# A change to a kernel

A Trainium2 kernel in Tile for eight cores. Each change is traced through the code before it is run; then its result is given, and at the end why.

## The inputs

From the reference program:

~~~python
D_MODEL = 1024
BATCH = 1
SEQ = 1024
DEPTH = 2
DEC_BATCH = 1
DEC_SEQ = 512
PAST_LEN = 128
HEAD_DIM = 64
CONV_WIDTH = D_MODEL // 2
CONV_K = 3
SWA_HEADS = D_MODEL // 128
SWA_KV_HEADS = SWA_HEADS // 4
WINDOW = 128
AX_HEADS = D_MODEL // 128
AX_KV_HEADS = AX_HEADS // 4
DIFF_HEADS = D_MODEL // 256
MEM_HEADS = 4
N_MEM = 256
GRID_W = 64
Q_BLOCK = 128
ROPE_THETA = 10000.0
EPS = 1e-6
NEG = -1e30
SWA_Q = SWA_HEADS * HEAD_DIM
SWA_KV = SWA_KV_HEADS * HEAD_DIM
AX_Q = AX_HEADS * HEAD_DIM
AX_KV = AX_KV_HEADS * HEAD_DIM
DIFF_QK = 2 * DIFF_HEADS * HEAD_DIM
DIFF_V = DIFF_HEADS * 2 * HEAD_DIM
MEM_WIDTH = MEM_HEADS * HEAD_DIM
MIX_WIDTH = CONV_WIDTH + SWA_Q + MEM_WIDTH
EVEN_SPLITS = (CONV_WIDTH, CONV_WIDTH, CONV_WIDTH, SWA_Q, SWA_KV, SWA_KV, MEM_WIDTH, MIX_WIDTH)
ODD_SPLITS = (AX_Q, AX_KV, AX_KV, DIFF_QK, DIFF_QK, DIFF_V, MEM_WIDTH, MIX_WIDTH)
IN_WIDTH = sum(EVEN_SPLITS)
N_EVEN = (DEPTH + 1) // 2
N_ODD = DEPTH // 2
_drawn_inputs = setup_float32
def setup_float32(seed: int = 0) -> dict:
    key = jax.random.key(0)
    ks = jax.random.split(key, 18)
    f32 = jnp.float32
    nrm = lambda k, shp, sc: jax.random.normal(k, shp, f32) * sc
    gain = lambda k, shp: 1.0 + 0.02 * jax.random.normal(k, shp, f32)
    return {
        'x_prompt': nrm(ks[0], (BATCH, SEQ, D_MODEL), 1.0),
        'x_sample': nrm(ks[1], (DEC_BATCH, DEC_SEQ, D_MODEL), 1.0),
        'mem_prompt': nrm(ks[2], (BATCH, N_MEM, D_MODEL), 1.0),
        'mem_sample': nrm(ks[3], (DEC_BATCH, N_MEM, D_MODEL), 1.0),
        'norm_g': gain(ks[4], (DEPTH, D_MODEL)),
        'w_in': nrm(ks[5], (DEPTH, D_MODEL, IN_WIDTH), D_MODEL ** -0.5),
        'w_out': nrm(ks[6], (DEPTH, MIX_WIDTH, D_MODEL), MIX_WIDTH ** -0.5),
        'mem_norm_g': gain(ks[7], (DEPTH, D_MODEL)),
        'w_mem_kv': nrm(ks[8], (DEPTH, D_MODEL, 2 * MEM_WIDTH), D_MODEL ** -0.5),
        'mem_qk_g': gain(ks[9], (DEPTH, 2, HEAD_DIM)),
        'conv_w': nrm(ks[10], (N_EVEN, CONV_K, CONV_WIDTH), CONV_K ** -0.5),
        'swa_qk_g': gain(ks[11], (N_EVEN, 2, HEAD_DIM)),
        'swa_sink': nrm(ks[12], (N_EVEN, SWA_HEADS), 0.5),
        'ax_qk_g': gain(ks[13], (N_ODD, 2, HEAD_DIM)),
        'diff_qk_g': gain(ks[14], (N_ODD, 2, HEAD_DIM)),
        'diff_lambda': nrm(ks[15], (N_ODD, 4, HEAD_DIM), 0.1),
        'diff_subln_g': gain(ks[16], (N_ODD, 2 * HEAD_DIM)),
    }
def setup_float32(seed=0):
    import zlib
    import numpy as np
    out = dict(_drawn_inputs(seed))
    spreads = {}
    factors = {'norm_g': 3.167,
     'mem_norm_g': 8.0,
     'mem_qk_g': 8.0,
     'swa_qk_g': 8.0,
     'swa_sink': 8.0,
     'ax_qk_g': 8.0,
     'diff_qk_g': 8.0,
     'diff_subln_g': 8.0}
    for name, (base, spread) in spreads.items():
        noise = np.random.default_rng([zlib.crc32(name.encode()), seed]).standard_normal(out[name].shape)
        drawn = base * np.exp(spread * noise) if base else spread * noise
        out[name] = __import__('jax').numpy.asarray(drawn.astype(out[name].dtype))
    for name, factor in factors.items():
        out[name] = (out[name] * factor).astype(out[name].dtype)
    return out
def setup_inputs():
    return {k: jnp.asarray(v).astype(jnp.bfloat16) for k, v in setup_float32(0).items()}
~~~

## The kernel

This version passes the check below. Parts that the changes do not touch are left out, as marked.

~~~python
import math
import ml_dtypes
import numpy as np
import concourse.bass as bass
from concourse import mybir, replica_groups as rg
from concourse.libnrt import PhysicalAddress
BF = mybir.dt.bfloat16
HF = mybir.dt.float16
F32 = mybir.dt.float32
AF = mybir.ActivationFunctionType
ALU = mybir.AluOpType
AX = mybir.AxisListType
GROUPS = [list(range(8))]
EPS = 1e-6
# ... lines 15 to 46 left out
        ps = np.arange(64) + 64 * c
# ... lines 48 to 75 left out
def kernel(tc, ins, outs):
    nc = tc.nc
    PE, V, S, G, SY = nc.tensor, nc.vector, nc.scalar, nc.gpsimd, nc.sync
# ... lines 79 to 85 left out
    with ExitStack() as es:
        cst = es.enter_context(tc.tile_pool(name="cst", bufs=1))
# ... lines 88 to 94 left out
        psS = pses.enter_context(tc.tile_pool(name="psS", bufs=2, space=bass.MemoryType.PSUM))
        psO = pses.enter_context(tc.tile_pool(name="psO", bufs=1, space=bass.MemoryType.PSUM))
        def pA(shape=(128, 512), dt=F32):
            return psA.tile(list(shape), dt, name="pA", tag="pA")
        def pG(shape=(128, 512), dt=F32):
            return psG.tile(list(shape), dt, name="pG", tag="pG")
# ... lines 101 to 118 left out
        S.dma_start(out=GrA[16:32, :], in_=ins["norm_g"][:, :].rearrange("l (k p) -> (l k) p", p=128))
        S.dma_start(out=GrA[32:48, :], in_=ins["mem_norm_g"][:, :].rearrange("l (k p) -> (l k) p", p=128))
# ... lines 121 to 136 left out
        def loadw(name, l, c0, c1, after=None):
# ... lines 138 to 169 left out
        def gains(Gr, key, cols):
            gT = pA((128, 64), BF)
# ... lines 172 to 196 left out
        def norm_rows(X, n, nm_, fl=None):
# ... lines 198 to 208 left out
            t = pA((128, 8, 128), HF)
# ... lines 210 to 232 left out
        def mm8(ps, lhsT, rhs, n=8):
# ... lines 234 to 261 left out
        qst = psO.tile([128, 32], F32, name="qst", tag="O")
# ... lines 263 to 274 left out
        def q_gemm(pr):
            ps = pG((128, 2, 196))
# ... lines 277 to 291 left out
        def q_out(pr, t1, t2):
            rp = pA((128, 2, 196))
# ... lines 294 to 318 left out
        mqT = [cst.tile([128, 2, 128], HF if l == 0 else BF, name=f"mqT{l}") for l in range(2)]
        mqbd = [cst.tile([128, 2, 128], HF if l == 0 else BF, name=f"mqbd{l}") for l in range(2)]
        def mq_evac(l, ps, st, pc, sc):
            n = ps.shape[2]
            G.memset(mqbd[l][:], 0.0)
            sq = wk.tile([128, 2, 196], BF, name="sq", tag="sq")
            S.activation(sq[:, :, 0:n], ps, AF.Square)
            S.copy(mqT[l][:], ps[:, :, pc])
            for g in range(2):
                h = slice(64 * g, 64 * g + 64)
                V.tensor_copy(mqbd[l][h, :, 64 * g:64 * g + 64], ps[h, :, sc])
            for i in range(2):
                head_stats(st, sq[:, i, 0:n], 16 + 2 * i, pc, sc)
        ps = pG((128, 2, 196))
        mq_block(ps, wkv0, 256, hr, 196)
        mq_evac(0, ps, qst, P0, S0)
# ... lines 335 to 350 left out
        own = pG((128, 196))
# ... lines 352 to 358 left out
        hal = pG()
# ... lines 360 to 365 left out
        kst = pA((128, 12))
# ... lines 367 to 369 left out
        _, khi, klo = rstd_hilo(kst[:, 0:12], 12, 128, 1.0 / 64, EPS, "k0")
        for c0, c1, ts_ in ((0, 384, (0, 1, 2)), (384, 704, (3, 4, 5))):
# ... lines 372 to 376 left out
            rp = pA()
            PE.matmul(rp[:, 0:w], lhsT=ident, rhs=t1[:, 0:w], start=True, stop=False)
            PE.matmul(rp[:, 0:w], lhsT=perm1, rhs=t2[:, 0:w], start=False, stop=True)
            bc = pA()
# ... lines 381 to 390 left out
        for half in range(2):
            ps = pG((128, 3, 128))
# ... lines 393 to 446 left out
        G_ = (slice(0, 64), slice(64, 128))
# ... lines 448 to 471 left out
        def mem_k():
            mkp = pG((128, 4, 64))
# ... lines 474 to 479 left out
        def mem_v():
            mvp = pG((128, 256))
# ... lines 482 to 484 left out
            mst = pA((64, 8))
# ... lines 486 to 488 left out
        def mem_send():
            mhi, mlo = mem_rs
            mbc = pA((128, 4, 64))
            for i in range(4):
                bcast_mm(mbc[:, i, :], mhi, mlo, 2 * i, 2, 64)
            for l in range(2):
                V.scalar_tensor_tensor(msend[:, l * 128:l * 128 + 128], mkr[:, 2 * l:2 * l + 2, :].rearrange("p a b -> p (a b)"),
                                       gqk[:, l:l + 1], mbc[:, 2 * l:2 * l + 2, :].rearrange("p a b -> p (a b)"), ALU.mult, ALU.mult)
            with tc.collective(replica_groups=GROUPS, shared_outs=[mall[:]], sems=1) as cc:
                inc = cc.remote_dma_broadcast_einops(mall[:], msend[:], remote_sem=cc.sems[0], repeat="R p f -> S p R f")
                cc.wait_inc(cc.sems[0], inc, acquire=[mall[:]])
            for l in range(2):
                for b in range(2):
                    for r in range(4):
                        G.tensor_copy(MV[32 * r:32 * r + 32, l, b, :, :],
                                      mall[64 * l + 32 * b:64 * l + 32 * b + 32, r:r + 5:4, 256:512])
                if l == 0:
                    wo[0] = cst.tile([128, 10, 1024], BF, name="wo", tag="wo")
                    G.tensor_copy(wo[0][:, :, 0:1], mall[:, 0, 0:10].unsqueeze(2))
            load_wo(0)
        def gated(l, dst_t, rows, src, zsl, tok):
            V.tensor_tensor(yT[l][rows, dst_t, tok], src, zs[l][rows, dst_t, zsl], ALU.mult)
        def swa_prompt(u):
            P = wk.tile([128, 4, 384], HF, name="P", tag="P")
            sm, bias = small(4, "sum"), small(4, "bias")
            for jj in range(2):
                j = 2 * u + jj
                sp = [psS.tile([128, 512], F32, name="S", tag="S") for _ in range(2)]
                for g in range(2):
                    PE.matmul(sp[g][:, 0:384], lhsT=qT0[G_[g], j, :], rhs=kT0[G_[g], 0:384], start=True, stop=True)
                softmax_masked([sp[g][:, 0:384] for g in range(2)], P, 384, scl0[:, 2 * j:2 * j + 2], 2 * jj, sl["mp"], nskj[:, j, :], bias, sm)
                yield
            sink_sums(sm, bias, skj[:, 2 * u:2 * u + 2, :])
            D = diags(sm, 4)
            yield
            yield from swa_pv(P, D, [(i, 128 * i, 128) for i in range(3)],
                              lambda O, g: gated(0, slice(4 + 2 * u, 6 + 2 * u), G_[g], O[G_[g], :].rearrange("p (a b c) -> p a b c", a=2, b=2)[:, :, g, :],
                                                 P0, slice(0, 128)))
        def swa_sample():
            P = wk.tile([128, 4, 384], HF, name="P", tag="P")
            sm, bias = small(4, "sum"), small(4, "bias")
            for jj in range(2):
                sp = [psS.tile([128, 512], F32, name="S", tag="S") for _ in range(2)]
                for i in range(2):
                    PE.matmul(sp[i][:, 0:320], lhsT=qbd0[:, 2 * jj + i, :], rhs=kT0[:, 384:704], start=True, stop=True)
                softmax_masked([t[:, 0:320] for t in sp], P, 320, scl0[:, 20 + 2 * jj:22 + 2 * jj], 2 * jj, sl["ms"],
                               nsks[:, 2 * jj:2 * jj + 2], bias, sm)
                yield
            sink_sums(sm, bias, sks[:])
            D = diags(sm, 4)
            yield
            yield from swa_pv(P, D, [(3, 0, 128), (4, 128, 64), (5, 192, 128)],
                              lambda O, g: gated(0, slice(4, 8), G_[g], O[G_[g], :].rearrange("p (a b c) -> p a b c", a=4, b=2)[:, :, g, :],
                                                 S0, slice(128, 192)))
        def swa_pv(P, D, tiles, fin):
            O, PTs = None, []
            for i in range(4):
                if i < 3:
                    vt, a0, n = tiles[i]
                    T = pA((128, 4, 128))
                    for s_ in range(4):
                        PE.matmul(T[0:n, s_, :], lhsT=P[:, s_, a0:a0 + n], rhs=D[:, s_, :], start=True, stop=True)
                    PT = wk.tile([128, 4, 128], HF, name="PT", tag="PT", bufs=3)
                    evac(PT[0:n], T[0:n])
                    PTs.append(PT)
                if i:
                    if O is None:
                        O = psO.tile([128, 512], F32, name="O", tag="O")
                    vt, a0, n = tiles[i - 1]
                    PE.matmul(O[:, :], lhsT=v0[0:n, vt, :], rhs=PTs[i - 1][0:n].rearrange("p a b -> p (a b)"), start=(i == 1), stop=(i == 3))
                if i == 3:
                    for g in range(2):
                        fin(O, g)
                yield
        def mem_prompt(l, scl, zp):
# ... lines 564 to 570 stand in the diff
                for g in range(2):
                    s_ = 2 * t_ + g
                    softmax(sp[g][:, 0:256], P[:, s_, 0:256], 256, scl[:, 16 + s_:17 + s_], s_, nmax, bias, sm)
                yield
            D = diags(sm, 4)
            yield
            PTs = []
            for kt in range(2):
                T = pA((128, 4, 128))
                for s_ in range(4):
                    PE.matmul(T[:, s_, :], lhsT=P[:, s_, 128 * kt:128 * kt + 128], rhs=D[:, s_, :], start=True, stop=True)
                PT = wk.tile([128, 4, 128], HF, name="PT", tag="PT", bufs=3)
                (evac if l == 0 else S.copy)(PT[:], T[:])
                PTs.append(PT)
                yield
            O = psO.tile([128, 2, 2, 128], F32, name="O", tag="O") if l == 0 else pG((128, 2, 2, 128))
            for t_ in range(2):
                for kt in range(2):
                    PE.matmul(O[:, t_, :, :], lhsT=MV[:, l, 0, kt, 128 * t_:128 * t_ + 128], rhs=PTs[kt][:, 2 * t_:2 * t_ + 2, :],
                              start=(kt == 0), stop=(kt == 1))
            for g in range(2):
                gated(l, slice(8, 10), G_[g], O[G_[g], :, g, :], zp, slice(0, 128))
        def mem_sample(l, scl, zq):
            P = wk.tile([128, 4, 384], HF, name="P", tag="P")
            nmax, sm, bias = small(4, "nmax"), small(4, "sum"), small(4, "bias")
            for t_ in range(2):
                sp = psS.tile([128, 512], F32, name="S", tag="S") if l == 0 else pG()
                PE.matmul(sp[:, 0:256], lhsT=mqbd[l][:, t_, :],
                          rhs=mall[:, :, l * 128 + t_ * 64 + 32:l * 128 + t_ * 64 + 64], start=True, stop=True)
                softmax(sp[:, 0:256], P[:, t_, 0:256], 256, scl[:, 28 + t_:29 + t_], t_, nmax, bias, sm)
            yield
            D = diags(sm, 2)
            yield
            T = pA((128, 2, 2, 128))
            for kt in range(2):
                for s_ in range(2):
                    PE.matmul(T[:, kt, s_, :], lhsT=P[:, s_, 128 * kt:128 * kt + 128], rhs=D[:, s_, :], start=True, stop=True)
            PT = wk.tile([128, 4, 128], HF, name="PT", tag="PT", bufs=3)
            (evac if l == 0 else S.copy)(PT[:], T[:].rearrange("p a b c -> p (a b) c"))
            yield
            O = psO.tile([128, 2, 2, 64], F32, name="O", tag="O") if l == 0 else pG((128, 2, 2, 64))
            for t_ in range(2):
                for kt in range(2):
                    PE.matmul(O[:, t_, :, :], lhsT=MV[:, l, 1, kt, 128 * t_:128 * t_ + 128], rhs=PT[:, 2 * kt + t_, :],
                              start=(kt == 0), stop=(kt == 1))
            for g in range(2):
                gated(l, slice(8, 10), G_[g], O[G_[g], :, g, :], zq, slice(128, 192))
        wz0c = loadw("w_in", 0, 3584, 3840)
        wgc = loadw("w_in", 0, 512, 1024)
        whc = loadw("w_in", 0, 1024, 1536)
        wgb = loadw("w_in", 0, 0, 512)
        def z0_tiles(tiles, w, paired, c0):
            ps = pG((128, 2, 196))
            for i in range(2):
                c = tiles[i] - c0
                if paired:
                    mm8p(ps[:, i, :], w, c, hr)
                else:
                    mm8(ps[:, i, :], lambda k: w[:, k, 128 * c:128 * c + 128], hr)
                if i == 1:
                    z_tile(0, ps, 196, list(tiles))
                yield
        def conv(u):
            def gemm(w):
                ps = pG((128, 2, 196))
                for i in range(2):
                    t_ = 2 * u + i
                    mm8(ps[:, i, :], lambda k: w[:, k, 128 * t_:128 * t_ + 128], hr)
                    if i == 0:
                        yield
                return ps
            gcp = yield from gemm(wgc)
            gcs = early.tile([128, 2, 196], F32, name="gcs", tag="gcs", bufs=1)
# ... lines 644 to 675 left out
        def wo0_first(u):
            wo0[u] = ps = pG((128, 2, 192))
# ... lines 678 to 701 left out
        with tc.manual_schedule(engines={mybir.EngineType.PE}):
# ... lines 703 to 706 left out
            for si, st in enumerate(order):
                next(st, None)
                for _ in range(2 if si < 3 else 1):
                    next(fl, None)
            for st in (d, e, fl):
                for _ in st:
# ... lines 713 to 735 left out
        xst = psO.tile([128, 2], F32, name="xst", tag="O")
# ... lines 737 to 754 left out
        e64 = cst.tile([128, 2], F32, name="e64")
        V.tensor_scalar(e1[:], ev[:], EPS, None, ALU.mult)
        V.tensor_scalar(e64[:], ev[:], 64 * EPS, None, ALU.mult)
# ... lines 758 to 764 left out
        one = late.tile([128, 128], BF, name="one")
        G.memset(one[:], 1.0)
        VA, VD = 130, 129
# ... lines 768 to 772 left out
        PP, SS = slice(0, 128), slice(128, 192)
        def rstd_rows(st, a, eps2):
            v = wk.tile([128, 2, 16], F32, name="rv", tag="rv", bufs=2)
            for i in range(2):
                V.tensor_scalar(v[:, i, :], st[:, i, 0:16], a, eps2[:, i:i + 1], ALU.mult, ALU.add)
            r = wk.tile([128, 2, 16], F32, name="rr", tag="rr", bufs=2)
            pow_neg_half(r[:].rearrange("p a b -> p (a b)"), v[:].rearrange("p a b -> p (a b)"), 32)
            hl = wk.tile([128, 2, 2, 16], BF, name="hl", tag="hl", bufs=2)
            V.tensor_copy(hl[:, :, 0, :], r[:])
            V.tensor_tensor(hl[:, :, 1, :], r[:], hl[:, :, 0, :], ALU.subtract)
            tp = pA((32, 192), BF)
            PE.transpose(tp[:, 0:128], hl[:, 0, :, :].rearrange("p a b -> p (a b)"), ident)
            PE.transpose(tp[:, 128:192], hl[0:64, 1, :, :].rearrange("p a b -> p (a b)"), ident[0:64, 0:64])
            sT = wk.tile([32, 192], BF, name="sT", tag="sT", bufs=2)
            S.copy(sT[:], tp[:, :])
            return sT
        def tok_stats(st, sq, t_):
            PE.matmul(st[:, 0, 2 * t_:2 * t_ + 2], lhsT=sq[:, PP], rhs=ind, start=True, stop=True)
            PE.matmul(st[0:64, 1, 2 * t_:2 * t_ + 2], lhsT=sq[:, SS], rhs=ind, start=True, stop=True)
        def rope_raw(raw, m, tabs, pm):
# ... lines 793 to 797 left out
            rp = pA((128, 2, 192))
# ... lines 799 to 803 left out
        def rope_scale(dst, rps, m, sT, t0):
            bc = pA((128, 2, 192))
# ... lines 806 to 808 left out
        kstat = psO.tile([128, 2, 16], F32, name="kstat", tag="O")
        V.memset(kstat[:], 64.0)
        kb1 = late.tile([128, 5, 192], BF, name="kb1")
        krs = []
        for grp in ((0,), (1, 2), (3, 4)):
            ps = pG((128, 2, 192))
            m = len(grp)
            for i, t_ in enumerate(grp):
                if t_ == 0:
                    mm8(ps[:, i, :], lambda k: wkv1[:, k, 0:128], hr1)
                else:
                    mm8(ps[:, i, :], lambda k: wdk1[:, k, 128 * (t_ - 1):128 * t_], hr1)
            t0 = grp[0]
            S.copy(kb1[:, t0:t0 + m, :], ps[:, 0:m, :])
            sq = wk.tile([128, 2, 196], BF, name="sq", tag="sq")
            S.activation(sq[:, 0:m, 0:192], ps[:, 0:m, :], AF.Square)
            for i, t_ in enumerate(grp):
                tok_stats(kstat, sq[:, i, 0:192], t_)
            krs.append(rope_raw(kb1[:, t0:t0 + m, :], m, rkx if t0 == 0 else rkd, perm2 if t0 == 0 else perm1))
        ksT = rstd_rows(kstat, 1.0 / 64, e1)
        vp = vvs[:, 0:VW]
        G.memset(vp[:, 0:VA].rearrange("p (g d) -> p g d", d=65)[:, :, 64:65], 1.0)
        G.memset(vp[:, VA:VW].rearrange("p (g d) -> p g d", d=VD)[:, :, 128:129], 1.0)
        ps = pG()
        for k in range(8):
            PE.matmul(ps[:, 0:128], lhsT=hp[:, k, 0:128], rhs=wkv1[:, k, 128:256], start=(k == 0), stop=(k == 7))
        for k in range(8):
            PE.matmul(ps[:, 128:512], lhsT=hp[:, k, 0:128], rhs=wdv1[:, k, 0:384], start=(k == 0), stop=(k == 7))
        S.activation(vp[:, 0:VA].rearrange("p (g d) -> p g d", d=65)[:, :, 0:64], ps[:, 0:128].rearrange("p (g d) -> p g d", d=64),
                     AF.Copy, scale=rx[:, 0:1])
        S.activation(vp[:, VA:VA + 3 * VD].rearrange("p (g d) -> p g d", d=VD)[:, :, 0:128],
                     ps[:, 128:512].rearrange("p (g d) -> p g d", d=128), AF.Copy, scale=rx[:, 0:1])
        ps = pG()
        for k in range(8):
            PE.matmul(ps[:, 0:128], lhsT=hp[:, k, 0:128], rhs=wdv1[:, k, 384:512], start=(k == 0), stop=(k == 7))
        S.activation(vp[:, VA + 3 * VD:VA + 3 * VD + 128], ps[:, 0:128], AF.Copy, scale=rx[:, 0:1])
        ps = pG((128, 320))
        for k in range(8):
            PE.matmul(ps[0:64, 0:128], lhsT=hp[:, k, 128:192], rhs=wkv1[:, k, 128:256], start=(k == 0), stop=(k == 7))
        for k in range(8):
            PE.matmul(ps[0:64, 128:320], lhsT=hp[:, k, 128:192], rhs=wdv1[:, k, 0:192], start=(k == 0), stop=(k == 7))
        for k in range(8):
            PE.matmul(ps[64:128, 0:320], lhsT=hp[:, k, 128:192], rhs=wdv1[:, k, 192:512], start=(k == 0), stop=(k == 7))
        S.activation(vvs[:, VW:VWS], ps[:, 0:320], AF.Copy, scale=rx[:, 1:2])
        kd = kvs[:, 0:960].rearrange("p (t n) -> p t n", n=192)
        for i, (t0, m) in enumerate(((0, 1), (1, 2), (3, 2))):
            rope_scale(kd[:, t0:t0 + m, :], krs[i], m, ksT, t0)
        kva = late.tile([128, 8, KW], HF, name="kva")
        vva = late.tile([128, 8, VWS], HF, name="vva")
        with tc.collective(replica_groups=GROUPS, shared_outs=[kva[:], vva[:]], sems=2) as cc:
            for i, (all_, own_) in enumerate(((vva, vvs), (kva, kvs))):
                inc = cc.remote_dma_broadcast_einops(all_[:], own_[:], remote_sem=cc.sems[i], repeat="R p f -> S p R f")
                cc.wait_inc(cc.sems[i], inc, acquire=[all_[:]])
        wq1 = loadw("w_in", 1, 0, 512)
        wz1b = loadw("w_in", 1, 3072, 3584, vva[:, 0, 0:8])
        wz1a = loadw("w_in", 1, 2560, 3072, vva[:, 0, 0:8])
        VS = wp.tile([128, 4, VW], HF, name="w", tag="w")
        G.memset(VS[:, :, 0:VA].rearrange("p k (g d) -> p k g d", d=65)[:, :, :, 64:65], 1.0)
        G.memset(VS[:, :, VA:VW].rearrange("p k (g d) -> p k g d", d=VD)[:, :, :, 128:129], 1.0)
        s0_ = VW
        for par in range(2):
            P_ = G_[par]
            for g in range(2):
                G.tensor_copy(VS[P_, :, 65 * g:65 * g + 64], vva[G_[0], par:8:2, s0_ + 64 * g:s0_ + 64 * g + 64])
            G.tensor_copy(VS[P_, :, VA:VA + 128], vva[G_[0], par:8:2, s0_ + 128:s0_ + 256])
            G.tensor_copy(VS[P_, :, VA + VD:VA + VD + 64], vva[G_[0], par:8:2, s0_ + 256:s0_ + 320])
            G.tensor_copy(VS[P_, :, VA + VD + 64:VA + VD + 128], vva[G_[1], par:8:2, s0_:s0_ + 64])
            for h in range(2):
                G.tensor_copy(VS[P_, :, VA + (2 + h) * VD:VA + (2 + h) * VD + 128],
                              vva[G_[1], par:8:2, s0_ + 64 + 128 * h:s0_ + 192 + 128 * h])
        KS = wp.tile([128, 5, 8, 64], HF, name="w", tag="w")
        for t_ in range(5):
            G.tensor_copy(KS[:, t_, :, :], kva[:, :, 192 * t_ + 128:192 * t_ + 192])
        KSf = KS[:].rearrange("p t r n -> p t (r n)")
# ... lines 883 to 890 stand in the diff
        hz = late.tile([128, 8, 192], HF, name="hz")
        scl1 = cst.tile([128, 32], F32, name="scl1")
        hzr = lambda k: hz[:, k, :]
        def z1_pair(u, pool=pG):
            ps = pool((128, 2, 192))
            for i in range(2):
                t_ = 2 * u + i
                if t_ < 4:
                    mm8p(ps[:, i, :], wz1a, t_, hzr)
                else:
                    wz, c = (wz1b, t_ - 4) if t_ < 8 else (wz1c, t_ - 8)
                    mm8(ps[:, i, :], lambda k: wz[:, k, 128 * c:128 * c + 128], hzr)
            z_tile(1, ps, 192, [2 * u, 2 * u + 1])
        rqd = rope_tab(sl["c192"], sl["s192"], 192, 4, "rqd", late)
        rqx = rope_tab(sl["cax"], sl["sax"], 192, 2, "rqx", late)
        qps, qraw = {}, {}
        def q1_gemm(pr):
            ps = pG((128, 2, 192))
            for i in range(2):
                t_ = 2 * pr + i
                if t_ < 4:
                    mm8p(ps[:, i, :], wq1, t_, hr1)
                else:
                    mm8(ps[:, i, :], lambda k: wdq1[:, k, 128 * (t_ - 4):128 * (t_ - 3)], hr1)
            qb = late.tile([128, 2, 192], BF, name="qb1", tag="qb1", bufs=2)
            S.copy(qb[:], ps[:, :, :])
            sq = wk.tile([128, 2, 196], BF, name="sq", tag="sq")
            S.activation(sq[:, :, 0:192], ps[:, :, :], AF.Square)
            qps[pr] = qb, sq
        def q1_post(pr):
            qb, sq = qps[pr]
# ... lines 922 to 929 stand in the diff
                G.tensor_copy(qbd1[G_[g], 4 * hf:4 * hf + 4, 64 * g:64 * g + 64], qh[G_[g], 4 * hf:4 * hf + 4, SS])
        with tc.manual_schedule(engines={mybir.EngineType.PE}):
            q1_gemm(2)
            q1_gemm(3)
            q1_post(2)
# ... lines 935 to 955 stand in the diff
        for i in range(2):
            V.tensor_tensor_reduce(lj[:], lamv[:, 128 * i:128 * i + 64], lamv[:, 128 * i + 64:128 * i + 128], 1.0, 0.0,
                                   ALU.mult, ALU.add, l2[:, i:i + 1])
        le = cst.tile([128, 2], F32, name="le")
        S.activation(le[:], l2[:], AF.Exp)
        nlam = cst.tile([128, 1], F32, name="nlam")
        V.tensor_tensor(nlam[:], le[:, 1:2], le[:, 0:1], ALU.subtract)
        V.tensor_scalar(nlam[:], nlam[:], -LAMBDA_INIT, None, ALU.add)
        gsub = cst.tile([128, 1], F32, name="gsub")
        V.tensor_scalar(gsub[:], gc[10], 1.0 - LAMBDA_INIT, None, ALU.mult)
        fill = {"B": pA, "M": lambda: psS.tile([128, 512], F32, name="S", tag="S")}
        def pB(shape=(128, 512), dt=F32):
            return fill["B"](shape, dt)
        def pM():
            return fill["M"]()
        zng = [late.tile([128, 128], BF, name=f"ng{i}") for i in range(4)]
        for t in zng:
            G.memset(t[:], 0.0)
        ngc = [0]
        def neg_rows(nm, n, dup):
            if n == 4:
                src = late.tile([128, 128], BF, name="ng", tag="ng4", bufs=2)
                G.memset(src[:], 0.0)
            else:
                src = zng[ngc[0] % 4]
                ngc[0] += 1
            for g in range(2):
                c = nm[:, 0:n] if dup else nm[:, n * g:n * g + n]
                G.tensor_copy(src[:, 64 * g:64 * g + n], c)
                G.tensor_tensor(src[:, 64 * g + n:64 * g + 2 * n], c, src[:, 64 * g:64 * g + n], ALU.subtract)
            tp = pB((128, 128), BF)
            PE.transpose(tp[:, :], src[:], ident)
            return tp
        def rmax(dst, src):
            V.tensor_reduce(dst, src, AX.X, ALU.max, negate=True)
        def max_half(tq, ktile, hf, nm, cols):
            sp = [pM() for _ in range(2)]
            for g in range(2):
                PE.matmul(sp[g][:, :], lhsT=qh[G_[g], tq, PP],
                          rhs=kva[G_[g], 4 * hf:4 * hf + 4, 192 * ktile:192 * ktile + 128], start=True, stop=True)
            for g in range(2):
                rmax(nm[:, hf, cols[g]:cols[g] + 1], sp[g][:, :])
        def max_join(nm):
            V.tensor_tensor(nm[:, 0, :], nm[:, 0, :], nm[:, 1, :], ALU.min)
            return nm[:, 0, :]
        def max_smp(tq, ktile, nm, col):
            sp = pM()
            PE.matmul(sp[:, :], lhsT=qbd1[:, tq, :], rhs=KSf[:, ktile, :], start=True, stop=True)
            rmax(nm[:, col:col + 1], sp[:, :])
        def small2(n, nm_):
            return wk.tile([128, n], F32, name=nm_, tag=nm_, bufs=3)
        def ptile():
            return late.tile([128, 2, 512], HF, name="PX", tag="PX", bufs=3)
        class Ax:
            def __init__(self, smp):
                self.smp = smp
                if smp:
                    self.nm = small2(4, "nms")
                    self.tasks = [lambda j=j: max_smp(j, 0, self.nm, j) for j in range(4)]
                    self.steps, self.n, self.tok = 2, 64, SS
                else:
                    self.nm = wk.tile([128, 2, 8], F32, name="nma", tag="nma", bufs=1)
                    self.tasks = [lambda j=j, hf=hf: max_half(j, 0, hf, self.nm, (j, 4 + j)) for j in range(4) for hf in range(2)]
                    self.steps, self.n, self.tok = 8, 128, PP
            def prep(self):
                n = self.n
                tp = neg_rows(self.nm[:, 0:4] if self.smp else max_join(self.nm), 4, self.smp)
                self.nb = nb = late.tile([128, 4, n], BF, name=f"nb{n}")
                if self.smp:
                    for g in range(2):
                        V.tensor_tensor(nb[G_[g]], tp[G_[g], 64 * g:64 * g + 64].unsqueeze(1).to_broadcast([64, 4, 64]),
                                        blk4[G_[g], :, 0:64], ALU.mult)
                else:
                    V.tensor_tensor(nb[:], tp[:, :].unsqueeze(1).to_broadcast([128, 4, 128]), blk4, ALU.mult)
            def T(self, i):
                PT, nb = ptile(), self.nb
                if self.smp:
# ... lines 1033 to 1036 left out
                    for u in range(2):
                        for g in range(2):
                            kt = 2 * i + u
                            PE.matmul(T[g][:, u, :], lhsT=KSf[G_[g], 0, 128 * kt:128 * kt + 128], rhs=qh[G_[g], 0:4, SS],
# ... lines 1041 to 1043 left out
                else:
# ... lines 1045 to 1047 left out
                    for g in range(2):
                        PE.matmul(T[g][:, :], lhsT=kva[G_[g], i, 0:128], rhs=qh[G_[g], 0:4, PP], start=False, stop=True)
# ... lines 1050 to 1052 left out
            def PV(self, i, PT):
                if i == 0:
                    self.O = [psP.tile([128, 4, 65], F32, name="Oa", tag="O") for _ in range(2)]
                O = self.O
                if self.smp:
                    for u in range(2):
                        kt = 2 * i + u
                        for g in range(2):
                            for j in range(4):
                                PE.matmul(O[g][0:64, j, :], lhsT=PT[:, g, 256 * u + 64 * j:256 * u + 64 * j + 64],
                                          rhs=VS[:, kt, 65 * g:65 * g + 65], start=(kt == 0 and j == 0), stop=(kt == 3 and j == 3))
                else:
                    for g in range(2):
                        for j in range(4):
                            PE.matmul(O[g][:, j, :], lhsT=PT[:, g, 128 * j:128 * j + 128], rhs=vva[:, i, 65 * g:65 + 65 * g],
                                      start=(i == 0 and j == 0), stop=(i == 7 and j == 3))
                if i == self.steps - 1:
                    n = self.n
                    self.on = on = late.tile([128, 4, 2, 64], BF, name="on", tag="on", bufs=2)
                    for g in range(2):
                        r = small2(4, "axr")
                        V.reciprocal(r[0:n, :], O[g][0:n, :, 64])
                        V.tensor_tensor(on[0:n, :, g, :], O[g][0:n, :, 0:64], r[0:n, :].unsqueeze(2).to_broadcast([n, 4, 64]), ALU.mult)
# ... lines 1076 to 1082 left out
        class Diff:
            def __init__(self, h, smp):
# ... lines 1085 to 1089 left out
                else:
                    self.steps = 2
                    self.nm = wk.tile([128, 2, 2], F32, name=f"nmd{h}", tag=f"nmd{h}", bufs=1)
                    self.tasks = [lambda hf=hf: max_half(4 + h, 1 + h, hf, self.nm, (0, 1)) for hf in range(2)]
            def prep(self):
                tp = neg_rows(self.nm[:, 0:1] if self.smp else max_join(self.nm), 1, self.smp)
                self.nT = wk.tile([128, 128], BF, name="nT", tag="nT", bufs=4)
                S.copy(self.nT[:], tp[:, :])
            def T(self, c):
# ... lines 1099 to 1106 left out
                for i in range(4):
                    for a in range(2):
                        if self.smp:
                            kk, qq = KSf[G_[a], 1 + h, 128 * i:128 * i + 128], qh[G_[a], 4 + h, SS]
                        else:
                            kk, qq = kva[G_[a], 4 * c + i, 192 * (1 + h):192 * (1 + h) + 128], qh[G_[a], 4 + h, PP]
# ... lines 1113 to 1116 left out
            def PV(self, c, PT):
                h = self.h
                if c == 0:
                    self.O = psP.tile([128, 2, VD], F32, name="Od", tag="O")
                O = self.O
                if self.smp:
                    for a in range(2):
                        for i in range(4):
                            PE.matmul(O[0:64, a, :], lhsT=PT[:, a, 64 * i:64 * i + 64], rhs=VS[:, i, VA + VD * h:VA + VD * h + VD],
                                      start=(i == 0 and a == 0), stop=(i == 3 and a == 1))
                    self.out(1, O, 64)
                    return
                for a in range(2):
                    for i in range(4):
                        kt = 4 * c + i
                        PE.matmul(O[:, a, :], lhsT=PT[:, a, 128 * i:128 * i + 128],
                                  rhs=vva[:, kt, VA + VD * h:VA + VD * h + VD],
                                  start=(kt == 0 and a == 0), stop=(kt == 7 and a == 1))
                if c == 1:
                    self.out(0, O, 128)
            def out(self, b, O, n):
                r = small2(2, "dfr")
                V.reciprocal(r[0:n, :], O[0:n, :, 128])
                V.tensor_tensor(r[0:n, 1:2], r[0:n, 1:2], nlam[0:n, :], ALU.mult)
                d = late.tile([128, 128], F32, name="dd", tag="dd", bufs=2)
                V.tensor_scalar(d[0:n, :], O[0:n, 0, 0:128], r[0:n, 0:1], None, ALU.mult)
                V.scalar_tensor_tensor(d[0:n, :], O[0:n, 1, 0:128], r[0:n, 1:2], d[0:n, :], ALU.mult, ALU.add)
                junk = late.tile([128, 128], BF, name="jk", tag="jk", bufs=2)
                ss = small2(1, "dss")
                S.activation(junk[0:n, :], d[0:n, :], AF.Square, accum_out=ss[0:n, :])
                vv, rr = small2(1, "dv"), small2(1, "dr")
                G.tensor_scalar(vv[0:n, :], ss[0:n, :], 1.0 / 128, EPS, ALU.mult, ALU.add)
                pow_neg_half(rr[0:n, :], vv[0:n, :], 1, slice(0, n))
                G.tensor_scalar(ob[b][0:n, self.h, :], d[0:n, :], rr[0:n, 0:1], None, ALU.mult)
            def fin(self):
                h = self.h
                n, t_ = (64, SS) if self.smp else (128, PP)
                tp = pB((128, 128), BF)
                PE.transpose(tp[:, 0:n], ob[int(self.smp)][0:n, h, :], ident[0:n, 0:n])
                V.scalar_tensor_tensor(yT[1][:, 4 + h, t_], tp[:, 0:n], gsub[:, 0:1], zs[1][:, 4 + h, t_], ALU.mult, ALU.mult)
        os_ = late.tile([128, 1536], BF, name="os")
        o0, o1 = outs
        oall = [None] * 3
        def wo_smp():
            ps = pB()
            for n in range(2):
                for i, k in enumerate(KO):
                    PE.matmul(ps[G_[n], :], lhsT=yT[1][:, k, SS], rhs=wo[1][:, k, 512 * n:512 * n + 512], start=(i == 0), stop=False)
                for f in range(4):
                    PE.matmul(ps[G_[n], 128 * f:128 * f + 128], lhsT=x1T[:, 4 * n + f, SS], rhs=ident2, start=False, stop=(f == 3))
            S.activation(os_[:, 1024:1536], ps[:, :], AF.Copy, scale=0.5)
        def wo_prompt(n, ks, first, last):
            if first:
                wops[n] = pM()
                for f in range(4):
                    PE.matmul(wops[n][:, 128 * f:128 * f + 128], lhsT=x1T[:, 4 * n + f, PP], rhs=ident2, start=(f == 0), stop=False)
            for i, k in enumerate(ks):
                PE.matmul(wops[n][:, :], lhsT=yT[1][:, k, PP], rhs=wo[1][:, k, 512 * n:512 * n + 512], start=False,
                          stop=(last and i == len(ks) - 1))
            if last:
                S.activation(os_[:, 512 * n:512 * n + 512], wops[n][:, :], AF.Copy, scale=0.5)
        def to_root(pieces):
            for i in pieces:
                oall[i] = wp.tile([128, 8, 512], BF, name="w", tag="w")
            with tc.collective(replica_groups=GROUPS, shared_outs=[oall[i][:] for i in pieces], sems=len(pieces)) as cc:
                for j, i in enumerate(pieces):
                    for arm in tc.SwitchCoreId([mybir.EngineType.Pool]):
                        r, nd = arm.logical % 8, arm.node_id_4
                        phys = [rg.logical_to_physical_core_id(arm.logical - r + q, nd) for q in range(8)]
                        root = PhysicalAddress.from_phys(phys[0], node_id=nd)
                        masks = [rg.get_dma_mask_from_physical(p_, phys[0]) for p_ in phys]
                        cc.remote_dma(oall[i][:, r, :], os_[:, 512 * i:512 * i + 512], remote_sem=cc.sems[j],
                                      pid=root.pnc, routing_id=root.rid, dma_engine_mask=masks[r])
                        if r == 0:
                            cc.wait_inc(cc.sems[j], sum(m_.bit_count() for m_ in masks), acquire=[oall[i][:]])
        KO = [8, 9, 4, 5, 6, 7, 0, 1, 2, 3]
        wops = [None, None]
        units = [Diff(0, False), Diff(0, True), Diff(1, True), Diff(2, True), Diff(3, True), Ax(True),
                 Diff(1, False), Diff(2, False), Diff(3, False), Ax(False)]
        tsteps = [(u, i) for u in units for i in range(u.steps)]
        tasks = [(ui, t) for ui, u in enumerate(units) for t in u.tasks]
        done, pend, fins = 0, [], []
        def run_tasks(upto):
            nonlocal done
            while done < min(upto, len(tasks)):
                tasks[done][1]()
                done += 1
        def need(ui):
# ... lines 1205 to 1229 stand in the diff
        psM = es.enter_context(tc.tile_pool(name="psM", bufs=2, space=bass.MemoryType.PSUM, reuse_waits="tile"))
        psB = es.enter_context(tc.tile_pool(name="psB", bufs=4, space=bass.MemoryType.PSUM, reuse_waits="tile"))
        psP = es.enter_context(tc.tile_pool(name="psP", bufs=2, space=bass.MemoryType.PSUM, reuse_waits="tile"))
        fill["B"] = lambda shape, dt: psB.tile(list(shape), dt, name="pB", tag="pB")
        fill["M"] = lambda: psM.tile([128, 512], F32, name="M", tag="M")
        with tc.manual_schedule(engines={mybir.EngineType.PE}):
            for si, (u, i) in enumerate(tsteps):
                ui = units.index(u)
                run_tasks(done + 1)
                if fins and fins[0][0] <= si:
                    fins.pop(0)[1].fin()
                PT = u.T(i)
                if si in (1, 3, 5):
                    z1_pair({1: 3, 3: 0, 5: 1}[si], pB)
                if si == 12:
                    wo_smp()
                if ui == 9 and i in (2, 4, 6):
                    if i < 6:
                        wo_prompt(i // 2 - 1, [8, 9, 4, 5], True, False)
                    else:
                        for n in range(2):
                            wo_prompt(n, [6, 7], False, False)
                run_tasks(min(done + 1, 6 + (18 * (si + 1)) // 12))
                if i == u.steps - 1 and ui + 1 < len(units):
                    run_tasks(need(ui + 1))
                    units[ui + 1].prep()
                if pend:
                    pu, pi, pp = pend.pop(0)
                    pu.PV(pi, pp)
                    if pi == pu.steps - 1:
                        fins.append((si + 3, pu))
                pend.append((u, i, PT))
            pu, pi, pp = pend.pop(0)
            pu.PV(pi, pp)
            fins.append((0, pu))
            for _, u in fins:
                u.fin()
        for n in range(2):
            wo_prompt(n, [0, 1, 2, 3], False, True)
        to_root((2, 0, 1))
        with tc.If(pid == 0):
            for n in range(2):
                SY.dma_start(out=o1[0, :, 512 * n:512 * n + 512].rearrange("(r p) c -> p r c", r=8), in_=oall[2][G_[n]])
            for i in range(2):
                SY.dma_start(out=o0[0, :, 512 * i:512 * i + 512].rearrange("(r p) c -> p r c", r=8), in_=oall[i][:])
~~~

## The check

Each version is built for the chip and then run in the instruction-level simulator with its race detector on. The run must end, and the outputs must be finite and agree with the reference within bounds. A version can fail by a data race, a semaphore race, a deadlock, NaN or inf, wrong values, a read of memory that it has not written, or a refusal by the build. The simulator fills memory that was never written with NaN and refuses most reads of bytes that still belong to an earlier tile. Tile gives a tile its slot at its first write; tiles of one tag take their slots in the order in which the code first writes them, while other ready work may be reordered; a deadlock over slots is found when the kernel is built. The race detector takes semaphore waits and drains, with what follows from them, as order. Queue order serves between TensorE's matmuls and transposes, except in the row-tile case below; on another engine it does not order a compute instruction's write after an earlier compute instruction's read, whatever the distance. It also counts as data races, when nothing orders them, two engines on one PSUM bank and 32-partition quadrant, reads included; two matmuls from different row tiles of one tiling mode into one bank and quadrant; and two Pool instructions in which different Q7 cores both read or both write the same 16 partitions, the cores being counted from each operand's start partition. A wait on an engine's compute instruction covers its earlier compute instructions. Most reads of SBUF or PSUM bytes last written under another tensor's name are refused, padding included.

## Change 1, to the kernel above

~~~diff
--- before.py
+++ after.py
@@ -564,7 +564,11 @@
             P = wk.tile([128, 4, 384], HF, name="P", tag="P")
             nmax, sm, bias = small(4, "nmax"), small(4, "sum"), small(4, "bias")
             for t_ in range(2):
-                sp = [psS.tile([128, 512], F32, name="S", tag="S") if l == 0 else pG() for _ in range(2)]
+                if l == 0:
+                    sp = [psS.tile([128, 512], F32, name="S", tag="S") for _ in range(2)]
+                else:
+                    sp = pG((128, 2, 256))
+                    sp = [sp[:, 0, :], sp[:, 1, :]]
                 for g in range(2):
                     PE.matmul(sp[g][:, 0:256], lhsT=mqT[l][G_[g], t_, :],
                               rhs=mall[G_[g], :, l * 128 + t_ * 64:l * 128 + t_ * 64 + 32], start=True, stop=True)
@@ -883,8 +887,10 @@
         wo[1] = cst.tile([128, 10, 1024], BF, name="wo", tag="wo")
         G.tensor_copy(wo[1][:, :, 0:1], kva[:, 0, 0:10].unsqueeze(2))
         load_wo(1)
-        qst1 = psO.tile([128, 2, 2, 16], F32, name="qst1", tag="O")
-        V.memset(qst1[:], 64.0)
+        qmst = psO.tile([128, 96], F32, name="qst1", tag="O")
+        V.memset(qmst[:], 64.0)
+        qst1 = qmst[:, 0:64].rearrange("p (h a b) -> p h a b", h=2, a=2)
+        mst1 = qmst[:, 64:96]
         qh = late.tile([128, 8, 192], HF, name="qh")
         qbd1 = late.tile([128, 8, 128], HF, name="qbd1")
         G.memset(qbd1[:], 0.0)
@@ -922,8 +928,9 @@
             for i in range(2):
                 tok_stats(qst1[:, pr // 2, :, :], sq[:, i, 0:192], 2 * pr + i)
             qraw[pr] = rope_raw(qb[:], 2, rqx if pr < 2 else rqd, perm2 if pr < 2 else perm1)
-        def q1_scale(hf):
-            qsT = rstd_rows(qst1[:, hf, :, :], 1.0, e64)
+        def q1_rstd(hf):
+            return rstd_rows(qst1[:, hf, :, :], 1.0, e64)
+        def q1_scale(hf, qsT):
             for pr in (2 * hf, 2 * hf + 1):
                 rope_scale(qh[:, 2 * pr:2 * pr + 2, :], qraw[pr], 2, qsT, 2 * pr)
             for g in range(2):
@@ -935,21 +942,22 @@
             ps = pG((128, 2, 192))
             mq_block(ps, wmq1, 0, hr1, 192)
             q1_post(3)
+            mq_evac(1, ps, mst1, PP, SS)
             q1_gemm(0)
-            q1_scale(1)
+            qsT = q1_rstd(1)
             rb = pA((128, 192))
             bcast_mm(rb[:, 0:128], rxh, rxl, 0, 1, 128)
             bcast_mm(rb[:, 128:192], rxh, rxl, 1, 1, 64)
+            q1_gemm(1)
+            q1_scale(1, qsT)
             for u in range(2):
                 V.tensor_tensor(hz[:, 4 * u:4 * u + 4, :], hp[:, 4 * u:4 * u + 4, :], rb[:, :].unsqueeze(1).to_broadcast([128, 4, 192]), ALU.mult)
-            mst1 = pA((128, 32))
-            V.memset(mst1[:], 1.0)
-            mq_evac(1, ps, mst1, PP, SS)
             v = wk.tile([128, 32], F32, name="hv", tag="hv", bufs=4)
             V.tensor_scalar(v[:, 0:20], mst1[:, 0:20], e64[:, 0:1], None, ALU.add)
             V.tensor_scalar(v[:, 20:32], mst1[:, 20:32], e64[:, 1:2], None, ALU.add)
             pow_neg_half(scl1[:], v[:], 32)
-            q1_gemm(1)
+            q1_post(0)
+            q1_post(1)
             z1_pair(4)
         lj = wk.tile([128, 64], F32, name="lj", tag="lj")
         l2 = cst.tile([128, 2], F32, name="l2")
@@ -1205,25 +1213,24 @@
             return sum(len(u.tasks) for u in units[:ui + 1])
         with tc.manual_schedule(engines={mybir.EngineType.PE}):
             d, e = mem_prompt(1, scl1, PP), mem_sample(1, scl1, SS)
-            next(d)
             run_tasks(1)
             next(d)
             run_tasks(2)
-            q1_post(0)
+            next(d)
             next(e)
-            q1_post(1)
+            qsT = q1_rstd(0)
+            next(d)
+            next(e)
+            z1_pair(2)
+            units[0].prep()
             run_tasks(3)
+            q1_scale(0, qsT)
             next(d)
-            units[0].prep()
-            z1_pair(2)
             run_tasks(4)
             next(d)
+            run_tasks(5)
             next(e)
-            next(d)
-            q1_scale(0)
-            run_tasks(5)
             next(d, None)
-            next(e)
             run_tasks(6)
             next(e, None)
         pses.close()
~~~

### Trace

1. Hunks in order.
 - `mem_prompt`: for `l == 1`, `sp` becomes two slices of one `pG((128, 2, 256))`. That is 2×256×4 = 2048 bytes per partition, tag `pG`, one bank in place of two.
 - `qst1`: a `[128, 96]` tile `qmst`, tag `O`. Columns 0:64 are `qst1`, columns 64:96 are `mst1`; one memset of 64.0.
 - `q1_scale` is split into `q1_rstd(hf)` and `q1_scale(hf, qsT)`.
 - First PE block: `mq_evac` moves ahead of `q1_gemm(0)`, `q1_gemm(1)` ahead of `q1_scale(1, qsT)`; the `pA` tile and memset of `mst1` go; `q1_post(0)` and `q1_post(1)` come into this block.
 - Second PE block: reordered `next(d)`, `next(e)`, `run_tasks`, `z1_pair(2)`, `prep`, `q1_scale(0, qsT)`.

2. `mem_prompt(1, ...)`, first trip, `t_ = 0`. The code is `sp = pG((128, 2, 256))` and `sp = [sp[:, 0, :], sp[:, 1, :]]`. Half 0 is bytes 0:1024 of the bank, half 1 is bytes 1024:2048. Then `PE.matmul(sp[g][:, 0:256], lhsT=mqT[l][G_[g], t_, :], rhs=mall[G_[g], :, ...])`.
 Shapes: lhsT is 64 partitions × 128 columns, rhs is 64 partitions × 8 × 32 = 256 columns, and the output is 128 partitions × 256 fp32. The indices and sizes are legal: `sp[g][:, 0:256]` covers each slice whole, and the softmax reads the same 256 columns.

3. Do the two halves disturb each other through `has_written`? The g = 1 matmul with `start=True` clears the bits of the whole bank, but g = 0 is a single matmul with `stop=True`, so nothing accumulates afterwards. The data of half 0 stay. That question closes on the two `start=True, stop=True` flags.

4. Are the two matmuls ordered? `G_ = (slice(0, 64), slice(64, 128))`, so g = 0 has its operands at partitions 0 to 63 and g = 1 at 64 to 127. With K = 64 and M = 128, these are row tiles at row 0 and row 64 of one tiling mode. Both outputs start at PSUM partition 0 and cover all four quadrants, now in one bank.
 The Trainium skill's page on PSUM says that different row tiles cannot access the same bank at the same time and that software must synchronise them; such writes into one bank and quadrant raise a collision, or silently give wrong sums. Its TensorE page shows why they overlap: matmuls in different row groups start about 4 ns apart and run concurrently.
 Between the two issues, the loop `for g in range(2)` contains nothing else. Both read `mqT[1]` and `mall`, written long before, and neither reads the other's result. No wait on the first matmul's completion stands between them. Both are TensorE instructions into one tile, and there Tile leaves queue order only, which does not serve across row tiles.
 Before the change, `pG()` was called once per g, so the writes had two live tiles and therefore two banks. The change removes exactly that separation. Finding: two unordered row-tile writes into one bank and quadrant.

5. The second trip, `t_ = 1`, takes a further `pG` tile and repeats the pair with `mqT[1][G_[g], 1, :]`. There is no middle trip. The `l == 0` branch still uses two `psS` tiles and is untouched. The conflict occurs twice per core.

6. Is the sample path affected likewise? In `mem_sample`, `lhsT=mqbd[l][:, t_, :]` uses all 128 partitions, one matmul per `sp`; no row tiles. It closes.

7. `qmst`: 96 × 4 = 384 bytes, one bank. Who writes the bytes first? `V.memset(qmst[:], 64.0)` covers all 96 columns, so `mst1` columns that `head_stats` does not write read 64.0 rather than the former 1.0. Both are positive and finite under `pow_neg_half`. `tok_stats` contracts all 128 partitions of `sq` with `start=True, stop=True`, so no group is open across the shared bank. The body of `head_stats` is left out, so its row grouping is not judged. Vector reads in `rstd_rows` beside later PE writes into `qmst` fall under Tile's same-bank ordering of two engines.

8. Can the slots lock? `qmst` holds tag `O` (one buffer) up to `q1_rstd(0)`. In the second block, `mem_prompt` and `mem_sample` for `l == 1` take `O` from `pG`, so nothing needs tag `O` meanwhile. `qb1` has two buffers: pairs 2 and 3 are released by `q1_post(2)` and `q1_post(3)`, both ahead of `q1_gemm(0)` and `q1_gemm(1)`.
 `sq` order is now gemm 2, gemm 3, mq, gemm 0, gemm 1, with at most two awaiting their posts. Previously pair 0, mq and pair 1 lay across one another, which needed more. `sT` has two buffers; `ksT` was finished with, and one `qsT` is live at a time. The count of `psG` buffers is left out, but the change asks for fewer `pG` tiles.

9. The generators. `d` yields five times: `t_` 0, `t_` 1, diags, kt 0, kt 1. The calls are five `next(d)` and one `next(d, None)`, so the sixth runs the tail with `gated`. `e` yields three times; three `next(e)` and one `next(e, None)` finish it.
 `units[0].prep()` needs both tasks of `Diff(0, False)`; `run_tasks(2)` comes before it. Those tasks read `qh[:, 4]`, written by `q1_scale(1, qsT)` in the first block. `q1_scale(0, qsT)` fills tiles 0 to 3 ahead of the `Ax` tasks, which lie past the sixth. `qraw[0]` and `qraw[1]` are set by the moved `q1_post` calls before that.

10. `mq_evac(1, ps, mst1, PP, SS)` writes `mqT[1]` and `mqbd[1]` before the second block reads them, and `scl1` follows from `mst1` before `softmax`. The order holds by tile dependencies.

11. Weighing. Slots, counts and first writes give no printed obstacle, and no operand is illegal at build. The pair of 64-row matmuls into one bank and four quadrants is adjacent in the PE queue under manual scheduling, so it arises on every schedule. Nothing printed turns it into an ordered pair, and the check counts it as a data race. The forecast is a failure by a data race, reported at the scores of `mem_prompt(1, ...)`.

Verdict before the run: it fails with a data race (chance of passing: 4 in 100).

### Result

The version failed with a data race.

~~~text
concourse.bass_interp.WorkerRaceCondition: Worker process crashed during simulation: 1 (exit code 1), 2 (exit code 1), 3 (exit code 1), 4 (exit code 1), 7 (exit code 1), 8 (exit code 1)
Worker 1 raised bass_rust.PsumBankConflict: PSUM bank conflict (core 0): PE WRITE(pG_2121) and the earlier PE WRITE(pG_2121) both use PSUM bank 1, partitions 0-31, and nothing orders them: the earlier instruction is PE instruction #2038 and engine PE is only synchronized with PE instructions through #1976. PSUM collision: two Tensor Engine matmuls from different row tiles (stationary operands at SBUF partitions 0 and 64, tiling mode 64x128) write the same PSUM bank quadrant (partitions 0-127 and 0-127) without ordering. The PE array runs different row tiles of one tiling mode concurrently; on  [cut]
Prior Instruction I-2122 :  PE Matmult out=[dt.float32@pG_2121_set:[[512, 128], [1, 256]]] in=[dt.float16@mall_695_set+128:[[4096, 64], [512, 8], [1, 32]], dt.bfloat16@mqT1_439_set:[[256, 64], [1, 128]]] start_tensor_calc=True stop_tensor_calc=True tile_size=(64, 128) tile_position=(0, 0) ldweights=False  layer=timed_kernel
Current Instruction I-2123 :  PE Matmult out=[dt.float32@pG_2121_set+256:[[512, 128], [1, 256]]] in=[dt.float16@mall_695_set+262272:[[4096, 64], [512, 8], [1, 32]], dt.bfloat16@mqT1_439_set+16384:[[256, 64], [1, 128]]] start_tensor_calc=True stop_tensor_calc=True tile_size=(64, 128) tile_position=(64, 0) ldweights=False  update:S[PE_88]+=2 layer=timed_kernel
Prior Instruction Traceback:
File "kernel.py", line 1217, in kernel
next(d)
File "kernel.py", line 573, in mem_prompt
PE.matmul(sp[g][:, 0:256], lhsT=mqT[l][G_[g], t_, :],
~~~

## Trying a fix

Step 4 found this fault: I-2122 and I-2123 are the g = 0 and g = 1 score matmuls, at tile positions (0, 0) and (64, 0), both into pG_2121 in PSUM bank 1. The repair must give each row tile its own live PSUM tile.

~~~diff
--- before.py
+++ after.py
@@ -568,6 +568,5 @@
                     sp = [psS.tile([128, 512], F32, name="S", tag="S") for _ in range(2)]
                 else:
-                    sp = pG((128, 2, 256))
-                    sp = [sp[:, 0, :], sp[:, 1, :]]
+                    sp = [pG() for _ in range(2)]
                 for g in range(2):
                     PE.matmul(sp[g][:, 0:256], lhsT=mqT[l][G_[g], t_, :],
~~~

Two live tiles never share a bank, so the pair of row tiles no longer meets, on either trip. The passing kernel also held two `pG` tiles there, and both are released by the softmax before the yield, so a slot deadlock is unlikely. The merged statistics tile and the new order stay. The remaining risk is a second fault behind the first, likely in the left-out `head_stats` or the buffer counts, but layer 0 uses a shared statistics tile in the same way. Chance of passing: 86 in 100.

The patched version passed the check.

The run confirms that one `pG()` tile per row tile clears the conflict, with no further fault in this check; the patched version was not run on a chip. The patch cures the fault. It gives up the change's packing in `mem_prompt`, where `l == 1` allocates as in the starting kernel. The merged `qmst` and the reordered blocks stay, though neither was tested alone. The try's "must give each row tile its own live PSUM tile" is stricter than the rule: a wait for the first matmul's completion before the second would also order the pair. The forecast's doubt about `head_stats` guessed at left-out lines.

## Why change 1 failed

The deciding rule is in the check and the Trainium skill's PSUM page: queue order does not keep different row tiles of one tiling mode apart in one bank and quadrant. Before the change, two separate `pG()` tiles, hence two banks, protected these lines.

A chip would be harmed: the PSUM page measures such pairs as error 1004 from 4 fp32 columns per matmul, and these write 256.

The trace in hindsight. The forecast before the first run was right, and step 4 decided it. False in step 8: "lay across one another, which needed more". Pair 0 and mq were two live `sq` tiles in the starting kernel; mq's reads were issued before `q1_gemm(1)`, leaving pairs 0 and 1, again two. At most two are needed in both versions. The body of `head_stats` (step 7), the buffer count of `psG` (step 8) and the sample tasks' count behind "past the sixth" (step 9) rest on left-out lines. The patched version keeps the merged `qmst`, the reordered blocks and the generator calls, so those doubts are settled for this check. It takes two `pG` tiles per trip again, so step 8's "fewer `pG` tiles" no longer holds at these scores.

To carry over. When a change packs two matmul outputs into one PSUM tile, compare the start partitions of their stationary operands: if the two are different row tiles of one tiling mode (here 64 rows each, from partitions 0 and 64) and the outputs share a bank and a quadrant, queue order does not serve: give each row tile its own bank or quadrant, or put a wait or an explicit drain between them.
